# A change to a kernel

A Trainium2 kernel in Tile. Each change is traced through the code before it is run; then its result is given, and at the end why.

## The inputs

From the reference program:

~~~python
D_MODEL = 2048
BATCH = 1
SEQ = 256
DEPTH = 1
ATT_PATTERNS = ((128, 1), (512, 4), (2048, 16))
N_GROUPS_A = len(ATT_PATTERNS)
HEADS_PER_GROUP = 8
HEAD_DIM = 64
N_HEADS_A = N_GROUPS_A * HEADS_PER_GROUP
QKV_WIDTH_A = N_HEADS_A * HEAD_DIM
WIDTH_A = HEADS_PER_GROUP * HEAD_DIM
ATT_BLOCK = 128
N_REL_BUCKETS = 32
REL_MAX_DIST = 2048
NEG_INF = -1e30
CHUNK = 128
WIDTH_B = 768
N_GROUPS_B = 6
GROUP_B = WIDTH_B // N_GROUPS_B
WIDTH_C = 768
SSM_GROUP = 16
N_GROUPS_C = WIDTH_C // SSM_GROUP
SSM_STATE = 64
DT_MIN = 1e-3
DT_MAX = 1e-1
N_BRANCH = 3
D_FF = -(-8 * D_MODEL // (3 * 256)) * 256
ALPHA = (2 * DEPTH) ** 0.25
BETA = (8 * DEPTH) ** -0.25
IN_SPLIT = (QKV_WIDTH_A, QKV_WIDTH_A, QKV_WIDTH_A, 2 * WIDTH_B, WIDTH_C, N_BRANCH * D_MODEL)
IN_COLS = sum(IN_SPLIT)
kernel_name = 'hybrid_dilated_attn_gmlp_s5_deepnorm'
_first_inputs = setup_inputs
_narrow_inputs = setup_inputs
~~~

The reference program's inputs, by name, type and shape:

~~~text
x: float32 [1, 256, 2048]
w_in: float32 [1, 2048, 13056]
b_in: float32 [1, 13056]
rel_bias: float32 [32, 24]
sgu_ln_g: float32 [1, 768]
sgu_ln_b: float32 [1, 768]
w_s: float32 [1, 6, 128, 128]
b_s: float32 [1, 6, 128]
lam_re: float32 [1, 48, 64]
lam_im: float32 [1, 48, 64]
log_dt: float32 [1, 48]
b_re: float32 [1, 48, 64, 16]
b_im: float32 [1, 48, 64, 16]
c_re: float32 [1, 48, 16, 64]
c_im: float32 [1, 48, 16, 64]
d_skip: float32 [1, 768]
w_glu: float32 [1, 768, 768]
b_glu: float32 [1, 768]
w_pa: float32 [1, 512, 2048]
w_pb: float32 [1, 768, 2048]
w_pc: float32 [1, 768, 2048]
w_o: float32 [1, 2048, 2048]
ln1_g: float32 [1, 2048]
ln1_b: float32 [1, 2048]
w_ffn_in: float32 [1, 2048, 11264]
w_ffn_out: float32 [1, 5632, 2048]
ln2_g: float32 [1, 2048]
ln2_b: float32 [1, 2048]
~~~

## The kernel

This version passes the check below. Parts that the changes do not touch are left out, as marked.

~~~python
import math
from contextlib import ExitStack
import numpy as np
import concourse.bass as bass
import concourse.tile as tile
from concourse import mybir
from concourse._compat import with_exitstack
F32 = mybir.dt.float32
F32R = mybir.dt.float32r
I32 = mybir.dt.int32
AF = mybir.ActivationFunctionType
ALU = mybir.AluOpType
D = 2048
S = 256
H = 8
KD = D // 128
NF = 44
ALPHA = 2.0 ** 0.25
EPS = 1e-5
NEG = -1e30
L_TAB = 13 * 127
NJ = 24
C_UC, C_Q, C_K, C_G2, C_ZU, C_G01, C_GLU, C_DS = 0, 6, 18, 30, 46, 52, 84, 90
@with_exitstack
def hybrid_layer(ctx: ExitStack, tc: tile.TileContext, d: dict, out: bass.AP):
    nc = tc.nc
    const = ctx.enter_context(tc.tile_pool(name="const", bufs=1))
    sb = ctx.enter_context(tc.tile_pool(name="sb", bufs=1))
    psp = ctx.enter_context(tc.tile_pool(name="psp", bufs=1, space=bass.MemoryType.PSUM))
    dram = ctx.enter_context(tc.tile_pool(name="dram", bufs=1, space=bass.MemoryType.DRAM))
    V, A, G, T = nc.vector, nc.scalar, nc.gpsimd, nc.tensor
    RAW_BUFS, HL_BUFS, AHEAD = 4, 4, 3
    def bank(tag="mm"):
        return psp.tile([128, 512], F32, tag=tag, bufs=4, name=f"ps_{tag}")
    def tmp(n=512):
        if n <= 256:
            t = sb.tile([128, 256], F32, tag="t1", bufs=6, name="tmp1")
        else:
            t = sb.tile([128, 512], F32, tag="t2", bufs=6, name="tmp2")
        return t[:, :n]
    def s6(shape, dt, name):
        return sb.tile(shape, dt, tag="s6", bufs=11, name=name)
    def copy_split(hi, lo, src, scale=1.0):
        A.activation(hi, src, AF.Copy, scale=scale)
        if scale == 1.0:
            V.tensor_tensor(lo, src, hi.bitcast(F32), op=ALU.subtract)
        else:
            V.scalar_tensor_tensor(lo, src, scale, hi.bitcast(F32), op0=ALU.mult, op1=ALU.subtract)
    class Unit:
        def __init__(self, src, k, n, mm, post=None, before=None, uses=1, home=None, fence=False):
            self.src, self.k, self.n = src, k, n
            self.mm, self.post, self.before = mm, post, before
            self.uses, self.home, self.fence = uses, home, fence
    units = []
    marks = {}
    def wide_mm(ps, h, l, act, k0, js, total):
        for j in js:
            k = k0 + j
            a = act(k)
            last = k == total - 1
            T.matmul(ps, lhsT=h[:, j * 128:(j + 1) * 128], rhs=a, start=k == 0, stop=last)
            T.matmul(ps[:, 0:256], lhsT=l[:, j * 128:(j + 1) * 128], rhs=a[:, 0:256],
                     start=False, stop=last, skip_group_check=True)
    def wide(srcs, kk, act, post, before=None, st=None, only=None):
        st = {} if st is None else st
        total = kk * len(srcs)
        def mk(u):
            def mm(h, l):
                if u == 0:
                    st["ps"] = bank()
                wide_mm(st["ps"], h, l, act, u * kk, range(kk), total)
            return mm
        for u, src in enumerate(srcs):
            if only is None or u == only:
                last = u == len(srcs) - 1
                units.append(Unit(src, kk, 128, mk(u), (lambda: post(st["ps"])) if last else None,
                                  before if u == 0 else None))
    def quad(items, act, hook=None, homes=None):
        sts = [{} for _ in items]
        held = []
        for i, (srcs, post) in enumerate(items):
# ... lines 82 to 84 left out
            def mm(h, l, i=i):
                held.append((h, l))
                if i == 3:
                    for q in range(2):
                        for e in range(4):
                            hook(q, e)
                            if q == 0:
                                sts[e]["ps"] = bank()
                            wide_mm(sts[e]["ps"], *held[e], act, 0, range(4 * q, 4 * q + 4), 16)
                    hook(2, 0)
            units.append(Unit(srcs[0], 8, 128, mm, uses=0, home=homes[i], fence=True))
        for i, (srcs, post) in enumerate(items):
            wide(srcs, 8, act, post, st=sts[i], only=1)
    def tall_mm(ps, h, l, act, k0, kk, n, t, total):
        for j in range(kk):
            k = k0 + j
            a = act(k)
            hs, ls = h[:, j * n:(j + 1) * n], l[:, j * n:(j + 1) * n]
            ah, al = a[:, t * 128:(t + 1) * 128], a[:, 256 + t * 128:256 + (t + 1) * 128]
            T.matmul(ps[:, :n], lhsT=ah, rhs=hs, start=k == 0, stop=False)
            T.matmul(ps[:, :n], lhsT=ah, rhs=ls, start=False, stop=False)
            T.matmul(ps[:, :n], lhsT=al, rhs=hs, start=False, stop=k == total - 1)
    def tall(srcs, kk, n, act, post, before=None, late=None):
        st = {}
        total = kk * len(srcs)
        first_held = len(srcs) - HL_BUFS if late else len(srcs)
        held = []
        def mk(u):
            def mm(h, l):
                if u == 0:
                    st["ps"] = [bank(), bank()]
                if u < first_held:
                    for t in range(2):
                        tall_mm(st["ps"][t], h, l, act, u * kk, kk, n, t, total)
                    return
                held.append((h, l))
                if u == len(srcs) - 1:
                    for t in range(2):
                        for i, (hh, ll) in enumerate(held):
                            tall_mm(st["ps"][t], hh, ll, act, (first_held + i) * kk, kk, n, t, total)
                            late(t, i)
                        post(st["ps"], t)
            return mm
        for u, src in enumerate(srcs):
            last = u == len(srcs) - 1
            units.append(Unit(src, kk, n, mk(u), (lambda: post(st["ps"])) if last and not late else None,
                              before if u == 0 else None,
                              uses=1 if u < first_held else HL_BUFS if last else 0))
    tasks = []
    def spawn(gen, rate=1, first=False):
        tasks.append((gen, rate, first))
        return gen
    def step_tasks(first):
        for it in list(tasks):
            for _ in range(it[1] if it[2] == first else 0):
                try:
                    next(it[0])
                except StopIteration:
                    tasks.remove(it)
                    break
    deferred = []
    def later(fn):
        deferred.append([fn, 1])
    def run_deferred():
        for it in list(deferred):
            if it[1] == 0:
                deferred.remove(it)
                it[0]()
            else:
                it[1] -= 1
    def finish(g):
        for it in list(tasks):
            if it[0] is g:
                for _ in g:
                    pass
                tasks.remove(it)
    with tc.manual_schedule():
        xT = sb.tile([128, KD, 512], F32R, tag="t32", bufs=1, name="xT")
        raws, hl = {}, {}
        def raw_tile():
            return sb.tile([128, 1024], F32, tag="raw", bufs=RAW_BUFS, name="raw")
        def load(n):
            u = units[n]
            r = raw_tile()
            nc.sync.dma_start(r[:, :u.k * u.n], u.src)
            raws[n] = r
        def split_h(n):
            u = units[n]
            m = u.k * u.n
            if u.home:
                h, l = u.home()
            else:
                h = sb.tile([128, 1024], F32R, tag="wh", bufs=HL_BUFS, name="wh")
                l = sb.tile([128, 1024], F32R, tag="wl", bufs=HL_BUFS, name="wl")
            A.activation(h[:, :m], raws[n][:, :m], AF.Copy)
            hl[n] = (h, l)
        def split_l(n):
            m = units[n].k * units[n].n
            h, l = hl[n]
            V.tensor_tensor(l[:, :m], raws.pop(n)[:, :m], h[:, :m].bitcast(F32), op=ALU.subtract)
        pos = {}
        def advance(ahead):
            seq = pos["seq"]
            while True:
                m = pos["h"]
                if m < pos["load"] and seq[m][1] < pos["n"] + 1 + ahead and (
                        units[seq[m][0]].home or pos["live"] < HL_BUFS):
                    split_h(seq[m][0])
                    pos["h"] += 1
                    pos["live"] += 0 if units[seq[m][0]].home else 1
                elif not top_up():
                    break
        def top_up():
            seq = pos["seq"]
            if pos["load"] < len(seq) and pos["load"] - pos["l"] < RAW_BUFS:
                load(seq[pos["load"]][0])
                pos["load"] += 1
                return True
            return False
        def remainders():
            while pos["l"] < pos["h"]:
                split_l(pos["seq"][pos["l"]][0])
                pos["l"] += 1
                top_up()
        s5 = {}
        bcol = const.tile([128, 96], F32, name="bcol")
        ident = const.tile([128, 128], F32, name="ident")
        def actx(k):
            return xT[:, k, :]
        def wb(i):
            return [d["w_b"][i, :, u * 8:(u + 1) * 8, :].rearrange("p k c -> p (k c)") for u in range(2)]
        def add_bias(ps, col, dst, scale=1.0):
            t = tmp(256)
            A.activation(t, ps[:, 256:512], AF.Identity, bias=bcol[:, col:col + 1], scale=scale)
            if scale == 1.0:
                V.tensor_tensor(dst, ps[:, 0:256], t, op=ALU.add)
            else:
                V.scalar_tensor_tensor(dst, ps[:, 0:256], scale, t, op0=ALU.mult, op1=ALU.add)
        big = {}
        def post_uc(c):
            def post(ps):
                if c == 0:
                    big["uT"] = s6([128, 6, 256], F32, "uT")
                add_bias(ps, C_UC + c, big["uT"][:, c, :])
                if c == 5:
                    spawn(s5_block(0), 3)
                    spawn(tables())
            return post
        def post_qk(nm, c, col, scale):
            def post(ps):
                if c % 6 == 0:
                    big[nm, c // 6] = s6([128, 6, 256], F32, f"{nm}{c // 6}")
                add_bias(ps, col + c, big[nm, c // 6][:, c % 6, :], scale)
            return post
        def load_row(nm, g, n):
            def before():
                big["row"] = tmp(n)
                nc.sync.dma_start(big["row"], d[nm][g * n:(g + 1) * n].partition_broadcast(128))
            return before
        def post_v(g):
            def post(ps):
                bv = big["row"]
                for t in range(2):
                    if g == 0:
                        big["v", t] = s6([128, 1536], F32, f"v{t}")
                    V.tensor_tensor(big["v", t][:, g * 512:(g + 1) * 512], ps[t], bv, op=ALU.add)
                if g == 2:
                    marks["att"] = spawn(attention(), first=True)
            return post
        def before_z():
            big["z0"] = sb.tile([128, 16, 256], F32, tag="t16", bufs=1, name="z0")
        def post_zu(c):
            def post(ps):
                add_bias(ps, C_ZU + c, big["z0"][:, c, :])
            return post
        def z0v(t):
            return big["z0"][:, 6 + 3 * t:9 + 3 * t, :].rearrange("p a b -> p (a b)")
        def post_zv(g):
            def post(ps):
                for t in range(2):
                    A.activation(z0v(t)[:, g * 384:(g + 1) * 384], ps[t][:, :384], AF.Copy)
                if g == 1:
                    finish(marks["att"])
                    marks["gmlp"] = spawn(gmlp())
            return post
        def s5_setup():
            P = s5["P"]
            PI = sb.tile([128, NJ], I32, tag="s5i", bufs=1, name="s5i")
            keep = const.tile([128, 3, NJ, 2], F32, name="s5keep")
            bm = s6([128, 2, NJ, 32], F32, "bm")
            bb = s6([128, 2, NJ, 32], F32, "bb")
            tmpb = s6([128, 2, NJ, 32], F32, "bbt")
            nc.sync.dma_start(bm, d["b_s5"])
            s5["keep"] = keep
            free = list(range(39, 2, -1))
            lr, li, ldt = P[:, 0, :], P[:, 1, :], P[:, 2, :]
            def new():
                return P[:, free.pop(), :]
            pt = new()
            def ts(o, a, s1, s2, op0, op1=None):
                if op1 is None:
                    G.tensor_scalar(o, a, s1, None, op0=op0)
                else:
                    G.tensor_scalar(o, a, s1, s2, op0=op0, op1=op1)
            def tt(o, a, b, op):
                G.tensor_tensor(o, a, b, op=op)
            def stt(o, a, s, b, op0, op1):
                ts(pt, a, s, None, op0)
                tt(o, pt, b, op1)
            MAGIC = 12582912.0
# ... lines 295 to 325 left out
            for _ in range(4):
                yield
            s, c = new(), new()
            V.tensor_scalar(s, q, 1.0 / math.factorial(13), None, op0=ALU.mult)
            V.tensor_scalar(c, q, 1.0 / math.factorial(16), None, op0=ALU.mult)
            for n in (14, 12, 10, 8, 6, 4, 2):
                V.scalar_tensor_tensor(c, c, (-1.0) ** (n // 2) / math.factorial(n), q, op0=ALU.add, op1=ALU.mult)
                if n > 2:
                    V.scalar_tensor_tensor(s, s, (-1.0) ** ((n - 4) // 2) / math.factorial(n - 3),
                                           r if n == 4 else q, op0=ALU.add, op1=ALU.mult)
            yield
            cm, sn = new(), new()
            V.scalar_tensor_tensor(sn, c, 1.0, s, op0=ALU.add, op1=ALU.mult)
# ... lines 339 to 357 left out
            tt(ci, ci, n2, ALU.mult)
            s5["cm"] = s6([128, 2, NJ, 32], F32, "cm")
            nc.sync.dma_start(s5["cm"], d["c_s5"])
            for _ in range(3):
                yield
            bc = [128, NJ, 32]
            crb, cib = cr.unsqueeze(2).to_broadcast(bc), ci.unsqueeze(2).to_broadcast(bc)
            for e, (p, m, op) in ((G, (0, 1, ALU.subtract)), (V, (1, 0, ALU.add))):
                e.tensor_tensor(bb[:, p], bm[:, p], crb, op=ALU.mult)
                e.tensor_tensor(tmpb[:, p], bm[:, m], cib, op=ALU.mult)
                e.tensor_tensor(bb[:, p], bb[:, p], tmpb[:, p], op=op)
                yield
            yield
            bbT = s6([128, 6, 2, 128], F32, "bbT")
            for c3 in range(3):
                ps = bank("sd")
# ... lines 374 to 380 left out
        def s5_block(b):
            if b == 0:
                for g in [marks["s5"]]:
                    finish(g)
                cm = s5["cm"]
                A.activation(cm[:, 1].rearrange("p j h -> p (j h)"), cm[:, 1].rearrange("p j h -> p (j h)"),
                             AF.Copy, scale=-1.0)
            uT, bbT, keep = big["uT"], s5["bbT"], s5["keep"]
            X = sb.tile([128, NJ, 2, 128], F32, tag="x24", bufs=1, name="X")
            s5["X"] = X
            Xq = X.rearrange("p (c jj) r t -> p c jj r t", jj=4)
            for cp in range(3):
                for jj in range(4):
                    pq, p0 = bank("sd"), 32 * jj
                    for c2 in range(2):
                        for ri in range(2):
                            c = 2 * cp + c2
                            u = uT[p0:p0 + 32, c, :].rearrange("p (r i) -> p r i", r=4)
                            o = (c2 * 2 + ri) * 128
                            T.matmul(pq[:, o:o + 128], lhsT=bbT[p0:p0 + 32, c, ri, :],
                                     rhs=u[:, :, 32 * b:32 * b + 32],
                                     start=True, stop=True, tile_position=(p0, 0))
                    A.activation(Xq[:, 2 * cp:2 * cp + 2, jj], pq.rearrange("p (c r t) -> p c r t", c=2, r=2),
                                 AF.Copy)
                    if jj % 2:
                        yield
            t1 = sb.tile([128, NJ, 2], F32, tag="sc", bufs=2, name="t1")
            t2 = sb.tile([128, NJ, 2], F32, tag="sc", bufs=2, name="t2")
            st = keep[:, 2]
            def col(t):
                return (t % 4) * 32 + t // 4
            for t in range(128):
                if t == 0:
                    if b == 0:
                        continue
                    prev = st
                else:
                    prev = X[:, :, :, col(t - 1)]
                cur = X[:, :, :, col(t)]
                G.tensor_tensor(t1, keep[:, 0], prev, op=ALU.mult)
                G.tensor_tensor(t2, keep[:, 1], prev[:, :, ::-1], op=ALU.mult)
                G.tensor_tensor(cur, cur, t1, op=ALU.add)
                G.tensor_tensor(cur, cur, t2, op=ALU.add)
            if b == 0:
                G.tensor_copy(st, X[:, :, :, col(127)])
        def s5_out(b):
            uT, X, cm = big["uT"], s5["X"], s5["cm"]
            for c in range(6):
                ps = bank("sd")
                for jj in range(4):
                    j = 4 * c + jj
                    for ri in range(2):
                        T.matmul(ps[32 * jj:32 * jj + 32, 0:128], lhsT=cm[:, ri, j, :], rhs=X[:, j, ri, :],
                                 start=ri == 0, stop=ri == 1, tile_position=(0, 32 * jj))
                u = uT[:, c, :].rearrange("p (r i) -> p r i", r=4)[:, :, 32 * b:32 * b + 32]
                V.scalar_tensor_tensor(u, u, bcol[:, C_DS + c:C_DS + c + 1],
                                       ps[:, 0:128].rearrange("p (r i) -> p r i", r=4), op0=ALU.mult, op1=ALU.add)
                yield
            if b == 0:
                spawn(s5_block(1), 3)
            else:
                for c in range(6):
                    if c % 3 == 0:
                        big["yc", c // 3] = s6([128, 3, 512], F32R, f"yc{c // 3}")
                    y = big["yc", c // 3][:, c % 3, :]
                    A.activation(uT[:, c, :], uT[:, c, :], AF.Gelu_apprx_tanh)
                    copy_split(y[:, 0:256], y[:, 256:512], uT[:, c, :])
                    if c % 2:
                        yield
        def act_yc(k):
            return big["yc", k // 3][:, k % 3, :]
        def act_yc2(k):
            return big["yc2", k // 3][:, k % 3, :]
        def post_glu(c):
            def post(ps):
                if c % 3 == 0:
                    big["yc2", c // 3] = s6([128, 3, 512], F32R, f"yc2{c // 3}")
                s = tmp(256)
                add_bias(ps, C_GLU + c, s)
                A.activation(s, s, AF.Tanh, scale=0.5)
                def rest():
                    V.scalar_tensor_tensor(s, s, 1.0, big["uT"][:, c, :], op0=ALU.add, op1=ALU.mult)
                    y = big["yc2", c // 3][:, c % 3, :]
                    copy_split(y[:, 0:256], y[:, 256:512], s, 0.5)
                later(rest)
            return post
        def tables():
            rel = sb.tile([33, 24], F32, tag="rel", bufs=1, name="rel")
            nc.sync.dma_start(rel[0:32, :], d["rel"])
            V.memset(rel[32:33, :], 1.0)
            tb = s6([8, 12, 127], F32, "tb")
            tb2 = tmp(127)[0:8]
            oh = s6([33, 1524], F32, "oh")
            nc.sync.dma_start(oh, d["oh"][:, 0:1524])
            oh2 = tmp(127)[0:33]
            nc.sync.dma_start(oh2, d["oh"][:, 1524:1651])
            for _ in range(5):
                yield
            for blk in range(4):
                ps = bank("sd")
                n = 4 if blk < 3 else 1
                for i in range(n):
                    m = blk * 4 + i
                    g = 0 if m < 7 else 1 + (m - 7) % 2
                    src = oh[:, m * 127:(m + 1) * 127] if m < 12 else oh2
                    T.matmul(ps[0:8, i * 128:i * 128 + 127], lhsT=rel[:, g * 8:(g + 1) * 8], rhs=src,
                             start=True, stop=True)
                if blk < 3:
                    V.tensor_copy(tb[:, blk * 4:blk * 4 + n, :],
                                  ps[0:8].rearrange("p (a b) -> p a b", b=128)[:, :, 0:127])
                else:
                    V.tensor_copy(tb2, ps[0:8, 0:127])
            s1 = dram.tile([8, L_TAB], F32, name="tab1")
            s2 = dram.tile([8, 64, L_TAB], F32, name="tab2")
            nc.sync.dma_start(s1[:, 0:1524], tb.rearrange("p a b -> p (a b)"))
            nc.sync.dma_start(s1[:, 1524:1651], tb2)
            for _ in range(4):
                yield
            for h2 in range(4):
                nc.sync.dma_start(s2[2 * h2:2 * h2 + 2],
                                  s1[2 * h2:2 * h2 + 2].unsqueeze(1).to_broadcast([2, 64, L_TAB]))
                yield
            big["tab"] = s2
        def load_bias(h, t):
            bt = tmp()
            a = big["tab"][h]
            for rr in range(2):
                rq = 2 * t + rr
                for half, blk in ((0, 3 - rq), (1, 7 + 2 * (1 - rr))):
                    src = bass.AP(tensor=a.tensor, offset=a.offset + blk * 127 + 63,
                                  ap=[[L_TAB - 1, 64], [127, 4], [1, 64]])
                    nc.sync.dma_start(bt[rr * 64:(rr + 1) * 64, half * 256:half * 256 + 256]
                                      .rearrange("p (a b) -> p a b", a=4), src)
            return bt
        def attention():
            order = [(hp, e) for hp in range(4) for e in range(2)]
            big["ya"] = [s6([128, 2, 512], F32R, f"ya{i}") for i in range(2)]
            nxt = [load_bias(0, t) for t in range(2)]
            yield
            pT = [[big["z0"][:, 12 + 2 * t:14 + 2 * t, :].rearrange("p a b -> p (a b)") for t in range(2)], None]
            def values(hp):
                ya = bank("sd")
                for t in range(2):
                    for c in range(4):
                        g = max(0, c - 1)
# ... lines 526 to 531 left out
                y = big["ya"][hp // 2][:, hp % 2, :]
                copy_split(y[:, 0:256], y[:, 256:512], ya[:, 0:256])
            for n, (hp, e) in enumerate(order):
                if n and e == 0:
# ... lines 536 to 542 left out
                for t in range(2):
                    for g in range(3):
# ... lines 545 to 549 left out
                        else:
                            o = lg[t][:, 256:512].rearrange("p (a g i) -> p a g i", a=2, g=2)[:, :, g - 1, :]
                            T.matmul(o, lhsT=qa, rhs=ka[:, t * 128:(t + 1) * 128], start=True, stop=True)
                yield
                pn = [tmp(256), tmp(256)]
                sm = [sb.tile([128, 4], F32, tag="sm", bufs=4, name="sm") for _ in range(2)]
                for t in range(2):
                    V.tensor_tensor_reduce(p[t], lg[t], p[t], -1.0, 3.0e38, ALU.add, ALU.min, sm[t][:, 0:1])
                    A.activation(p[t], p[t], AF.Exp, bias=sm[t][:, 0:1], scale=-1.0, accum_out=sm[t][:, 1:2])
                for t in range(2):
                    V.reciprocal(sm[t][:, 2:3], sm[t][:, 1:2])
# ... lines 561 to 563 left out
                    V.tensor_scalar(p[t][:, 0:256], p[t][:, 0:256], sm[t][:, 2:3], None, op0=ALU.mult)
                yield
                pt = [bank("sd"), bank("sd")]
                for t in range(2):
# ... lines 568 to 570 left out
                if e == 1:
                    pT[1] = [tmp(), tmp()]
                for t in range(2):
                    A.activation(pT[e][t], pt[t], AF.Copy)
                yield
            values(3)
        def gmlp():
            row = [tmp(384) for _ in range(2)]
            big["gm"] = s6([128, 2, 768], F32, "gm")
            mask = tmp()
            wms = []
            for g in range(2):
# ... lines 583 to 586 left out
            def load_w(g):
                wms.append(tmp())
                nc.sync.dma_start(wms[g], d["ws"][g])
            for g in range(3):
                load_w(g)
            yield
            big["zu"] = s6([128, 6, 256], F32, "zu")
            zv = big["zv"] = s6([128, 2, 768], F32, "zv")
            for t in range(2):
                for g in range(2):
                    z = z0v(t)[:, g * 384:(g + 1) * 384]
                    V.tensor_tensor(z, z, row[g], op=ALU.add)
                yield
            for t in range(2):
                A.activation(zv[:, t, :], z0v(t), AF.Gelu_apprx_tanh)
            st = sb.tile([128, 2, 2, 6], F32, tag="sm2", bufs=1, name="st")
            mv = sb.tile([128, 2, 2], F32, tag="sm3", bufs=1, name="mv")
            rs = sb.tile([128, 2], F32, tag="sm4", bufs=1, name="rs")
            for i in range(2):
                A.activation(big["zu"][:, 3 * i:3 * i + 3, :], big["z0"][:, 3 * i:3 * i + 3, :], AF.Gelu_apprx_tanh)
            yield
            for t in range(2):
                for g in range(2):
                    V.bn_stats(st[:, t, g, :], zv[:, t, g * 384:(g + 1) * 384])
                V.bn_aggr(mv[:, t, :], st[:, t].rearrange("p a b -> p (a b)"))
                yield
            rstd(mv[:, :, 1], rs, 2)
            yield
            for t in range(2):
                V.tensor_scalar(zv[:, t, :], zv[:, t, :], mv[:, t, 0:1], rs[:, t:t + 1],
                                op0=ALU.subtract, op1=ALU.mult)
                yield
            gm = big["gm"]
            for t in range(2):
                V.tensor_tensor(zv[:, t, :], zv[:, t, :], gm[:, 0, :], op=ALU.mult)
                yield
                V.tensor_tensor(zv[:, t, :], zv[:, t, :], gm[:, 1, :], op=ALU.add)
                yield
            bs = s6([128, 6, 256], F32, "bs")
            nc.sync.dma_start(bs, d["b_s"].rearrange("g t -> (g t)").partition_broadcast(128))
            for g in range(3, 5):
                load_w(g)
            def mask_w(g):
                V.tensor_tensor(wms[g], wms[g], mask, op=ALU.mult)
            for g in range(2):
                mask_w(g)
                yield
            for g in range(6):
                wm = wms[g]
# ... lines 636 to 638 left out
                for s in range(2):
                    T.matmul(ps[:, 0:256], lhsT=zv[:, s, g * 128:(g + 1) * 128], rhs=wm[:, s * 256:(s + 1) * 256],
                             start=s == 0, stop=s == 1)
                yield
                if g % 3 == 0:
                    big["yb", g // 3] = s6([128, 3, 512], F32R, f"yb{g // 3}")
                V.tensor_tensor(bs[:, g, :], ps[:, 0:256], bs[:, g, :], op=ALU.add)
                V.tensor_tensor(bs[:, g, :], bs[:, g, :], big["zu"][:, g, :], op=ALU.mult)
                if g < 4:
                    mask_w(g + 2)
                yield
                y = big["yb", g // 3][:, g % 3, :]
                copy_split(y[:, 0:256], y[:, 256:512], bs[:, g, :])
        eps = const.tile([128, 2], F32, name="eps")
        for i in range(2):
            G.memset(eps[:, i:i + 1], (EPS, 4 * EPS)[i])
        def rstd(var, out, n, i=0):
            w = sb.tile([128, 4, 2], F32, tag="nw", bufs=2, name="nw")
            v, r, t, y = (w[:, i, :n] for i in range(4))
            A.activation(r, var, AF.Sqrt, bias=eps[:, i:i + 1])
            V.tensor_scalar(v, var, (EPS, 4 * EPS)[i], None, op0=ALU.add)
            V.reciprocal(y, r)
            V.tensor_tensor(t, y, y, op=ALU.mult)
            V.tensor_tensor(t, t, v, op=ALU.mult)
            V.tensor_scalar(t, t, -0.5, 1.5, op0=ALU.mult, op1=ALU.add)
            V.tensor_tensor(out, y, t, op=ALU.mult)
        def gate(f, b):
            if b < 2:
                return big["gx"][:, f % 6, :]
            return big["g2", f // 6][:, f % 6, :]
        def post_gate(f, b):
            def post(ps):
                if (f, b) == (0, 0):
                    big["gx"] = s6([128, 6, 256], F32, "gx")
                if b == 2 and f % 6 == 0:
                    big["g2", f // 6] = s6([128, 6, 256], F32, f"g2{f // 6}")
                s = gate(f, b)
                add_bias(ps, (C_G2 + f) if b == 2 else C_G01 + 2 * f + b, s)
                later(lambda: A.activation(s, s, AF.Tanh, scale=0.5))
            return post
        def act_p(k):
            if k < 4:
                return big["ya"][k // 2][:, k % 2, :]
            if k < 10:
                return big["yb", (k - 4) // 3][:, (k - 4) % 3, :]
            return act_yc2(k - 10)
        def p_unit(f, b, before=None):
            k0, k1 = ((0, 4), (4, 10), (10, 16))[b]
            st = {}
            def mm(h, l):
                st["ps"] = o = bank()[:, 0:256]
                for j in range(k1 - k0):
                    a = act_p(k0 + j)
                    hs, ls = h[:, j * 128:(j + 1) * 128], l[:, j * 128:(j + 1) * 128]
                    T.matmul(o, lhsT=hs, rhs=a[:, 0:256], start=j == 0, stop=False)
                    T.matmul(o, lhsT=hs, rhs=a[:, 256:512], start=False, stop=False)
                    T.matmul(o, lhsT=ls, rhs=a[:, 0:256], start=False, stop=j == k1 - k0 - 1)
            def post():
                if (f, b) == (0, 0):
                    big["mab"] = sb.tile([128, 16, 256], F32, tag="t16", bufs=1, name="mab")
                if b == 2 and f % 3 == 0:
                    big["m", f // 3] = s6([128, 3, 512], F32R, f"m{f // 3}")
                g, m = gate(f, b), big["mab"][:, f, :]
                V.scalar_tensor_tensor(g if b else m, g, 1.0, st["ps"], op0=ALU.add, op1=ALU.mult)
                if b:
                    (G if b == 2 else V).tensor_tensor(m, m, g, op=ALU.add)
                if b == 2:
                    y = big["m", f // 3][:, f % 3, :]
                    later(lambda: copy_split(y[:, 0:256], y[:, 256:512], m))
            units.append(Unit(d["w_p"][f, :, k0:k1, :].rearrange("p k c -> p (k c)"), k1 - k0, 128, mm, post, before))
        def act_m(k):
            return big["m", k // 3][:, k % 3, :]
        def residual(g, ps, t, x, z, scale):
            V.scalar_tensor_tensor(z, x, scale, ps, op0=ALU.mult, op1=ALU.add)
            V.bn_stats(big["st"][:, t, g, :], z)
        def zcols(t, g):
            return big["z"][:, t, g * 512:(g + 1) * 512]
        def load_res(g):
            def before():
                if g == 0:
                    big["z"] = sb.tile([128, 2, D], F32, tag="t16", bufs=1, name="z")
                    big["st"] = sb.tile([128, 2, 4, 6], F32, tag="lnst", bufs=1, name="lnst")
                if g == 1:
                    ln1_load()
                big["x"] = [tmp(), tmp()]
                for t in range(2):
                    nc.sync.dma_start(big["x"][t], d["x_tok"][t * 128:(t + 1) * 128, g * 512:(g + 1) * 512])
            return before
        def post_o(g):
            def post(ps, t=None):
                for e in range(2) if t is None else [t]:
                    residual(g, ps[e], e, big["x"][e], zcols(e, g), 2 * ALPHA)
                if t is not None:
                    norm_stats(t, 1)
                    ln1_norm(V, t, 0)
                    for c in range(1, 3):
                        ln1_norm(G, t, c)
            return post
        def late_o(t, i):
            pass
        def norm_stats(t, i=0):
            mv = sb.tile([128, 4], F32, tag="sm", bufs=4, name="mv")
            V.bn_aggr(mv[:, 0:2], big["st"][:, t].rearrange("p a b -> p (a b)"))
            rstd(mv[:, 1:2], mv[:, 2:3], 1, i)
            V.scalar_tensor_tensor(mv[:, 3:4], mv[:, 0:1], -1.0, mv[:, 2:3], op0=ALU.mult, op1=ALU.mult)
            big["mv", t] = mv
        def norm(eng, t, c, wg, wb_):
            z, mv = zcols(t, c), big["mv", t]
            if eng is V:
                u = tmp()
                V.scalar_tensor_tensor(u, z, mv[:, 0:1], wg, op0=ALU.subtract, op1=ALU.mult)
                V.scalar_tensor_tensor(z, u, mv[:, 2:3], wb_, op0=ALU.mult, op1=ALU.add)
            else:
                A.activation(z, z, AF.Identity, scale=mv[:, 2:3], bias=mv[:, 3:4])
                G.tensor_tensor(z, z, wg, op=ALU.mult)
                G.tensor_tensor(z, z, wb_, op=ALU.add)
        def ln1_load():
            big["ln1"] = [s6([128, 3, 512], F32, "ln1") for _ in range(3)]
            for i, nm in enumerate(("ln1_g", "ln1_b")):
                for c in range(4):
                    nc.sync.dma_start(ln1_w(i, c), d[nm][c * 512:(c + 1) * 512].partition_broadcast(128))
        def ln1_w(i, c):
            m = i * 4 + c
            return big["ln1"][m // 3][:, m % 3, :]
        def ln1_norm(eng, t, c):
            norm(eng, t, c, ln1_w(0, c), ln1_w(1, c))
        def ln1_turn(t, c):
            if "x1T" not in big:
                big["x1T"] = sb.tile([128, KD, 512], F32R, tag="t32", bufs=1, name="x1T")
            ps = bank("sd")
            for k in range(4):
                T.transpose(ps[:, k * 128:(k + 1) * 128], zcols(t, c)[:, k * 128:(k + 1) * 128], ident)
            big["turn", t, c] = ps
        def ln1_split(t, c):
            y = big["x1T"][:, c * 4:c * 4 + 4, :]
            copy_split(y[:, :, t * 128:(t + 1) * 128], y[:, :, 256 + t * 128:256 + (t + 1) * 128],
                       big["turn", t, c].rearrange("p (k t) -> p k t", k=4))
        def ln1_hook(q, e):
            todo = {(0, 0): [(0, 0), (1, 0)], (0, 1): [(0, 1)], (0, 2): [(0, 2)], (0, 3): [(1, 1)],
                    (1, 0): [(0, 3)], (1, 1): [(1, 2)], (1, 2): [(1, 3)]}
            for t, c in todo.get((q, e), ()):
                ln1_turn(t, c)
                ln1_split(t, c)
            if q == 0 and e in (1, 2):
                ln1_norm(V, e - 1, 3)
            if (q, e) == (0, 3):
                advance(5)
                remainders()
        def home_x24(i):
            def home():
                if i == 0:
                    big["pre"] = sb.tile([128, 3, 2, 1024], F32R, tag="x24", bufs=1, name="pre")
                return big["pre"][:, i, 0, :], big["pre"][:, i, 1, :]
            return home
        def home_s6():
            return s6([128, 1024], F32R, "preh"), s6([128, 1024], F32R, "prel")
        def act_x1(k):
            return big["x1T"][:, k, :]
        def h_tile(f):
            if f < 12:
                if f == 0:
                    big["h0"] = sb.tile([128, 12, 512], F32R, tag="x24", bufs=1, name="h0")
                return big["h0"][:, f, :]
            i = (f - 12) // 3
            if (f - 12) % 3 == 0 and ("h", i) not in big:
                big["h", i] = s6([128, 3, 512], F32R, f"h{i}")
            return big["h", i][:, (f - 12) % 3, :]
        def act_h(k):
            return big["h0"][:, k, :] if k < 12 else big["h", (k - 12) // 3][:, (k - 12) % 3, :]
        def sum_halves(ps):
            s = tmp(256)
            A.activation(s, ps[:, 256:512], AF.Copy)
            V.tensor_tensor(s, ps[:, 0:256], s, op=ALU.add)
            return s
        def post_f1(f, up):
            def post(ps):
                s = sum_halves(ps)
                if not up:
                    w = tmp(256)
                    A.activation(w, s, AF.Tanh, scale=0.5)
                    V.scalar_tensor_tensor(w, w, 1.0, s, op0=ALU.add, op1=ALU.mult)
                    big["silu"] = w
                else:
                    w = big["silu"]
                    V.tensor_tensor(w, w, s, op=ALU.mult)
                    y = h_tile(f)
                    copy_split(y[:, 0:256], y[:, 256:512], w, 0.5)
            return post
        def post_f2(g):
            def post(ps, t=None):
                if (g, t) == (0, None):
                    big["st"] = sb.tile([128, 2, 4, 6], F32, tag="lnst", bufs=1, name="lnst")
                for e in range(2) if t is None else [t]:
                    residual(g, ps[e], e, zcols(e, g), zcols(e, g), ALPHA)
                if t is not None:
                    norm_stats(t)
                    for c in range(4):
                        ln2_norm(G if t == 0 and c else V, t, c)
            return post
        def ln2_load():
            w = sb.tile([128, 2, D], F32, tag="t32", bufs=1, name="ln2w")
            for i, nm in enumerate(("ln2_g", "ln2_b")):
                nc.sync.dma_start(w[:, i, :], d[nm].partition_broadcast(128))
            big["ln2"] = w
        def ln2_norm(eng, t, c):
            w, sl = big["ln2"], slice(c * 512, (c + 1) * 512)
            norm(eng, t, c, w[:, 0, sl], w[:, 1, sl])
            orows = out.rearrange("(i r) c -> r i c", r=4)
            nc.sync.dma_start(orows[2 * t:2 * t + 2, :, sl], zcols(t, c))
        quad([(wb(c), post_uc(c)) for c in range(4)], actx)
        for c in range(4, 6):
            wide(wb(c), 8, actx, post_uc(c))
        for c in range(12):
            wide(wb(6 + c), 8, actx, post_qk("q", c, C_Q, 0.125))
        for c in range(12):
            wide(wb(18 + c), 8, actx, post_qk("k", c, C_K, 1.0))
        for g in range(3):
            tall([d["w_v"][g, i].rearrange("p k c -> p (k c)") for i in range(8)], 2, 512, actx, post_v(g),
                 before=load_row("b_v", g, 512))
        for c in range(6):
            wide(wb(46 + c), 8, actx, post_zu(c), before=before_z if c == 0 else None)
        for g in range(2):
            tall([d["w_zv"][g, i].rearrange("p k c -> p (k c)") for i in range(8)], 2, 384, actx, post_zv(g))
        def gates(f, b):
            wide(wb(30 + f if b == 2 else 52 + 2 * f + b), 8, actx, post_gate(f, b))
        def glu(c):
            wide([d["w_glu"][c].rearrange("p k c -> p (k c)")], 6, act_yc, post_glu(c),
                 before=(lambda: finish(marks["y1"])) if c == 0 else None)
        marks["a"] = len(units)
        gates(0, 0)
        for b in range(2):
            for f in range(16):
                if f < 15:
                    gates(f + 1, b)
                else:
                    gates(0, b + 1)
                p_unit(f, b, (lambda: finish(marks["gmlp"])) if (f, b) == (0, 1) else None)
        for f in range(1, 14):
            gates(f, 2)
        marks["glu"] = len(units)
        for c in range(6):
            glu(c)
        for f in range(14, 16):
            gates(f, 2)
        for f in range(16):
            p_unit(f, 2)
        for g in range(4):
            if g == 3:
                marks["o3"] = len(units)
            tall([d["w_o"][g, i].rearrange("p k c -> p (k c)") for i in range(8)], 2, 512, act_m, post_o(g),
                 before=load_res(g), late=late_o if g == 3 else None)
        f1 = []
        marks["f1"] = len(units)
        for f in range(NF):
            for up in range(2):
                f1.append(([d["w_f1"][2 * f + up, :, u * 8:(u + 1) * 8, :].rearrange("p k c -> p (k c)")
                            for u in range(2)], post_f1(f, up)))
        quad(f1[:4], act_x1, hook=ln1_hook, homes=[home_x24(i) for i in range(3)] + [home_s6])
        for srcs, post in f1[4:]:
            wide(srcs, 8, act_x1, post)
        for g in range(4):
            tall([d["w_f2"][g, i].rearrange("p k c -> p (k c)") for i in range(22)], 2, 512, act_h, post_f2(g),
                 before=ln2_load if g == 0 else None, late=(lambda t, i: None) if g == 3 else None)
        Y0, Y1 = marks["a"], marks["glu"] - 8
        def load_x(i):
            r = raw_tile()
            nc.sync.dma_start(r, d["xT"][:, i * 4:(i + 1) * 4, :].rearrange("p k t -> p (k t)"))
            return r
        def split_x(i, r):
            rv = r.rearrange("p (k t) -> p k t", k=4)
            y = xT[:, i * 4:(i + 1) * 4, :]
            copy_split(y[:, :, 0:256], y[:, :, 256:512], rv)
        s5["P"] = sb.tile([128, 40, NJ], F32, tag="x24", bufs=1, name="s5p")
        nc.gpsimd.dma_start(s5["P"][:, 0:3, :], d["s5p"])
        nc.gpsimd.dma_start(bcol, d["bcol"])
        nc.gpsimd.dma_start(ident, d["ident"])
        r0 = load_x(0)
        load(0)
        r1 = load_x(1)
        r2 = load_x(2)
        split_x(0, r0)
        split_h(0)
        split_l(0)
        split_x(1, r1)
        load(1)
        r3 = load_x(3)
        G.tensor_scalar(bcol[:, C_Q:C_Q + 12], bcol[:, C_Q:C_Q + 12], 0.125, None, op0=ALU.mult)
        split_x(2, r2)
        split_h(1)
        split_l(1)
        split_x(3, r3)
        seq = [(m, m) for m in range(len(units))]
        first = marks["f1"]
        early = [(first + i, marks["o3"]) for i in range(4)]
        pos.update(load=2, h=2, l=2, live=2, seq=seq[:marks["o3"]] + early + seq[marks["o3"]:first] + seq[first + 4:])
        marks["s5"] = spawn(s5_setup())
        for n, u in enumerate(units):
            pos["n"] = n
            if not u.fence:
                advance(AHEAD)
            if n not in hl or n in raws or u.uses != 1:
                remainders()
            if u.before:
                u.before()
            u.mm(*hl.pop(n))
            pos["live"] -= u.uses
            if n == Y0:
                spawn(s5_out(0), 3)
            if n == Y1:
                marks["y1"] = spawn(s5_out(1), 2)
            step_tasks(True)
            if u.post:
                u.post()
            run_deferred()
            step_tasks(False)
            if not u.fence:
                remainders()
_OUT = (S, D)
def _bucket(dist):
    max_exact = 16
    dd = np.maximum(dist, 1).astype(np.float32)
    scale = (32 - max_exact) / math.log(2048 / max_exact)
    large = max_exact + (np.log(dd / max_exact) * scale).astype(np.int32)
    large = np.minimum(large, 31)
    return np.where(dist < max_exact, dist, large).astype(np.int32)
def _one_hot():
    oh = np.zeros((33, 13, 127), np.float32)
    y = np.arange(127)
    for m in range(13):
        g, dl = (0, m - 3) if m < 7 else (1 + (m - 7) % 2, (m - 7) // 2 - 1)
        dil = (1, 4, 16)[g]
        dist = -4 * (y - 63) - dl
        ok = (dist >= 0) & (dist % dil == 0) & (dist <= 128 * dil)
        b = _bucket(np.maximum(dist, 0))
        oh[b[ok], m, y[ok]] = 1.0
        oh[32, m, ~ok] = NEG
    return oh.reshape(33, 13 * 127)
def _perm(a, axis):
    a = np.moveaxis(a, axis, 0)
    a = a.reshape((64, 4) + a.shape[1:]).swapaxes(0, 1).reshape(a.shape)
    return np.moveaxis(a, 0, axis)
def _lay_out(inp):
    g = {n: np.asarray(a) for n, a in inp.items()}
    o = {}
    x = _perm(g["x"][0], 0)
    o["x_tok"] = x
    o["xT"] = x.T.reshape(KD, 128, S).transpose(1, 0, 2)
    w, b = g["w_in"][0], g["b_in"][0]
    def ftiles(a):
        k, n = a.shape
        return a.reshape(k // 128, 128, n // 128, 128).transpose(2, 1, 0, 3)
    def ktiles(a, n, kk):
        k, m = a.shape
        return a.reshape(k // (128 * kk), kk, 128, m // n, n).transpose(3, 0, 2, 1, 4)
    q, k, v, zu, zv, uc = (slice(0, 1536), slice(1536, 3072), slice(3072, 4608), slice(4608, 5376),
                           slice(5376, 6144), slice(6144, 6912))
    gl = [slice(6912 + i * D, 6912 + (i + 1) * D) for i in range(3)]
    g01 = np.stack([ftiles(w[:, gl[0]]), ftiles(w[:, gl[1]])], 1).reshape(32, 128, KD, 128)
    o["w_b"] = np.concatenate([ftiles(w[:, s]) for s in (uc, q, k, gl[2], zu)] + [g01])
    b01 = np.stack([b[gl[0]].reshape(16, 128), b[gl[1]].reshape(16, 128)], 1).reshape(32, 128)
    o["bcol"] = np.concatenate([b[s].reshape(-1, 128) for s in (uc, q, k, gl[2], zu)] + [b01] +
                               [g["b_glu"][0].reshape(6, 128), g["d_skip"][0].reshape(6, 128)]).T
    o["w_v"] = ktiles(w[:, v], 512, 2)
    o["w_zv"] = ktiles(w[:, zv], 384, 2)
    o["b_v"], o["b_zv"] = b[v], b[zv]
    o["w_glu"] = ftiles(g["w_glu"][0])
    o["w_p"] = np.concatenate([ftiles(g[n][0]) for n in ("w_pa", "w_pb", "w_pc")], axis=2)
    o["w_o"] = ktiles(g["w_o"][0], 512, 2)
    f1 = g["w_ffn_in"][0]
    ff = f1.shape[1] // 2
# ... lines 1009 to 1023 left out
    def states(a):
        return a.reshape(NJ, 2, 64).transpose(1, 2, 0).reshape(128, NJ)
    ldt = np.broadcast_to(g["log_dt"][0][:, None], (48, 64))
    o["s5p"] = np.stack([states(g["lam_re"][0]), states(g["lam_im"][0]), states(ldt)], 1)
    def block_diagonal(a):
        r = np.zeros((2, 64, NJ, 2, 16), np.float32)
        a = a.reshape(NJ, 2, 64, 16)
        for e in range(2):
            r[e, :, :, e, :] = a[:, e].transpose(1, 0, 2)
        return r.reshape(128, NJ, 32)
# ... lines 1034 to 1039 left out
def kernel(**inputs):
# ... lines 1041 to 1044 left out
    for n, a in _lay_out(inputs).items():
        arrays[f"in_{n}_dram"] = a
        d[n] = nc.dram_tensor(f"in_{n}_dram", a.shape, mybir.dt.from_np(a.dtype), kind="ExternalInput").ap()
    out = nc.dram_tensor("out_0_dram", _OUT, F32, kind="ExternalOutput").ap()
# ... lines 1049 to 1053 left out
~~~

## The check

Each version is built for the chip and then run in the instruction-level simulator with its race detector on. The run must end, and the outputs must be finite and agree with the reference within bounds. A version can fail by a data race, a semaphore race, a deadlock, NaN or inf, wrong values, a read of memory that it has not written, or a refusal by the build. The simulator fills memory that was never written with NaN and refuses most reads of bytes that still belong to an earlier tile. Tile gives a tile its slot at its first write; tiles of one tag take their slots in the order in which the code first writes them, while other ready work may be reordered; a deadlock over slots is found when the kernel is built.

## Change 1, to the kernel above

~~~diff
--- before.py
+++ after.py
@@ -443,10 +443,12 @@
                     if c % 3 == 0:
                         big["yc", c // 3] = s6([128, 3, 512], F32R, f"yc{c // 3}")
                     y = big["yc", c // 3][:, c % 3, :]
-                    A.activation(uT[:, c, :], uT[:, c, :], AF.Gelu_apprx_tanh)
+                    if c == 0:
+                        for i in range(2):
+                            A.activation(uT[:, 3 * i:3 * i + 3, :], uT[:, 3 * i:3 * i + 3, :], AF.Gelu_apprx_tanh)
+                        yield
                     copy_split(y[:, 0:256], y[:, 256:512], uT[:, c, :])
-                    if c % 2:
-                        yield
+                    yield
         def act_yc(k):
             return big["yc", k // 3][:, k % 3, :]
         def act_yc2(k):
@@ -455,14 +457,18 @@
             def post(ps):
                 if c % 3 == 0:
                     big["yc2", c // 3] = s6([128, 3, 512], F32R, f"yc2{c // 3}")
-                s = tmp(256)
+                if c == 0:
+                    big["gs"] = s6([128, 6, 256], F32, "gs")
+                s = big["gs"][:, c, :]
                 add_bias(ps, C_GLU + c, s)
-                A.activation(s, s, AF.Tanh, scale=0.5)
+                y = big["yc2", c // 3][:, c % 3, :]
                 def rest():
                     V.scalar_tensor_tensor(s, s, 1.0, big["uT"][:, c, :], op0=ALU.add, op1=ALU.mult)
-                    y = big["yc2", c // 3][:, c % 3, :]
-                    copy_split(y[:, 0:256], y[:, 256:512], s, 0.5)
-                later(rest)
+                    later(lambda: copy_split(y[:, 0:256], y[:, 256:512], s, 0.5))
+                def tanh():
+                    A.activation(s, s, AF.Tanh, scale=0.5)
+                    later(rest)
+                later(tanh)
             return post
         def tables():
             rel = sb.tile([33, 24], F32, tag="rel", bufs=1, name="rel")
@@ -899,7 +905,7 @@
         for g in range(4):
             tall([d["w_f2"][g, i].rearrange("p k c -> p (k c)") for i in range(22)], 2, 512, act_h, post_f2(g),
                  before=ln2_load if g == 0 else None, late=(lambda t, i: None) if g == 3 else None)
-        Y0, Y1 = marks["a"], marks["glu"] - 8
+        Y0, Y1 = marks["a"], marks["glu"] - 15
         def load_x(i):
             r = raw_tile()
             nc.sync.dma_start(r, d["xT"][:, i * 4:(i + 1) * 4, :].rearrange("p k t -> p (k t)"))
@@ -945,7 +951,7 @@
             if n == Y0:
                 spawn(s5_out(0), 3)
             if n == Y1:
-                marks["y1"] = spawn(s5_out(1), 2)
+                marks["y1"] = spawn(s5_out(1))
             step_tasks(True)
             if u.post:
                 u.post()
~~~

### Trace

1. Hunks in diff order.
   - `s5_out`: six Gelu calls on `uT[:, c, :]` become two calls on `uT[:, 3 * i:3 * i + 3, :]` at c == 0, followed by a yield. Every c now yields. This touches `uT` and the `yc` tiles (tag "s6").
   - `post_glu`: the `tmp(256)` scratch becomes a slice of a new "s6" tile `gs` [128, 6, 256]. Tanh, the multiply and `copy_split` become three chained `later` calls. This touches `gs`, `uT` and `yc2`.
   - `Y1`: moves from `marks["glu"] - 8` to `marks["glu"] - 15`.
   - Spawn of `s5_out(1)`: the rate drops from 2 to 1.

2. Gelu merging. Do both calls see finished `uT` columns? The loop with `V.scalar_tensor_tensor(u, u, ...)` runs c = 0..5 and completes before the `else` branch, so all six columns are written in code order before the first Gelu. Each call reads and writes 3 × 256 = 768 fp32 per partition, SBUF to SBUF on ScalarE, with in-place identical patterns. `copy_split` at c = 0 reads column 0 after both calls. Tile tracks these read-after-write pairs, so this closes.

3. Does `s5_out(1)` still finish in time? Its yields are six in the matmul loop, one after Gelu and six after the copies, 13 in all. From unit glu−15 at one step per unit, that is 14 resumptions, the last falling at glu−2. Even if it were late, `finish(marks["y1"])` runs as the `before` of the first glu unit and drains it. `yc` is therefore complete before `act_yc` is read.

4. Is glu−15 too early for `s5["X"]` of block 1? `s5_out(0)` is spawned at Y0 = `marks["a"]` with rate 3, and at its end it spawns `s5_block(1)` with rate 3, which has six yields. These take only a few units after Y0. Between Y0 and glu lie 2 gate units, 32 × (2 + 1) units of the b = 0, 1 loop, and 26 units of `gates(f, 2)` for f = 1..13. The code of `s5_block(1)` is thus issued long before glu−15. Runtime waits on the scan are Tile's.

5. Slots of "s6" (11) around glu. `ya` is last read in the b = 0 projections and `yb` in the b = 1 projections; `gx` ends with b = 1. The last p_unit of b = 1 is before glu−26. At glu the live tiles are `uT`, `yc` × 2, `g2` × 3, `gs` and `yc2` × 2, nine in all. Later, p_unit(f, 2) writes six `m` tiles, by which time `uT`, `yc` and `gs` have had their last reads in code order: `yc2` 2 + `g2` 3 + `m` 6 = 11 at most, and `g2[0]` ends after f = 5. No allocation waits for a tile whose last reader comes later in code. A slot deadlock is not visible here.

6. New `gs` bytes. At c == 0 `big["gs"]` is set, and `s = big["gs"][:, c, :]` is first written by `add_bias(ps, C_GLU + c, s)` and then read by Tanh. Columns are distinct per c, the closures bind c, s and y per `post` call, and all six writes precede their own reads. Operands are SBUF fp32, except `ps`, the single PSUM input of VectorE. This is legal.

7. Now the deferral chain. How many units pass between `post` and `copy_split`? `later` appends `[fn, 1]`; `run_deferred` walks `list(deferred)`, decrements an entry at 1, and runs an entry at 0. An entry appended from within a running function is not in the copied list. For a glu post at unit N:
   - N: `later(tanh)` is appended, then run_deferred takes it 1 → 0.
   - N+1: tanh runs and appends `rest` at 1.
   - N+2: `rest` 1 → 0.
   - N+3: `rest` runs and appends the copy at 1.
   - N+4: the copy 1 → 0.
   - N+5: `copy_split` is issued.
   Previously Tanh ran at N, with the multiply and the copy at N+1.

8. Where do the readers stand? `glu(c)` passes one source, so it is one unit; c = 0..5 occupy glu+0..glu+5. `gates(14, 2)` and `gates(15, 2)` use `wb(...)`, which returns two sources, so they occupy glu+6..glu+9. `p_unit(0, 2)` appends one unit, at glu+10.
   Copies by c: c = 0 at glu+5, c = 3 at glu+8, c = 4 at glu+9, c = 5 at glu+10.

9. Order inside unit glu+10. The driver runs `u.mm(*hl.pop(n))`, then `step_tasks(True)`, `u.post()`, and only then `run_deferred()`. `p_unit(0, 2)` has k0, k1 = 10, 16, and its mm loops j = 0..5 over `act_p(10 + j)`, that is `act_yc2(j)`. For j = 5 this is `big["yc2", 1][:, 2, :]`. Its two halves are the `hi` and `lo` outputs of the c = 5 `copy_split`, issued later in the same unit. Could anything else write that slice earlier? `yc2[1]` is otherwise written only for c = 3 (slice 0) and c = 4 (slice 1). Could `before` drain it? Its default is None for `p_unit(f, 2)`, and `finish` affects tasks, not `deferred`. No line closes this.

10. Consequence. The matmul with `rhs=a[:, 0:256]` at j = 5 precedes the write of that slice in the traced program. Tile derives dependencies from access order, so it makes a write-after-read edge: the copy waits for the matmul, and nothing makes the matmul wait for the copy. The tile already has its slot from the c = 3 copy at glu+8, so the read does not become a slot cycle. The bytes at slice 2 are unwritten by this tile and belong to whatever used that slot earlier. The simulator refuses such a read. For f = 1 the slice is already written, so only the first projection unit is hit, on every schedule.

11. Weighing. The task retiming, the Gelu merge and the slot pressure all close. The off-by-one in the chain, with the copy at glu+10 after the mm of glu+10, is certain. Stale bytes would also give wrong values for f = 0, but the refused read is met first. The forecast is a failure by a read of data the tile has not written.

Verdict before the run: it reads memory that it has not written, or goes out of bounds (chance of passing: 4 in 100).

### Result

The version read memory that it had not written, or went out of bounds.

~~~text
RuntimeError: Attempt to read data for sbuf tensor yc21_7719 (id: 947) accessed memory that's potentially conflicting with
  - yb1_5036 (line 42, id: 580)
~~~

## Trying a fix

Steps 7 to 10 found it: `yc21_7719` (id 947) is `big["yc2", 1]`, read at slice 2 in glu+10 before its copy. `yb1_5036` (id 580, line 42) is the earlier owner of those bytes. The last copy must be issued by glu+9, so its wait entry is shortened.

~~~diff
--- before.py
+++ after.py
@@ -465,5 +465,5 @@
                 def rest():
                     V.scalar_tensor_tensor(s, s, 1.0, big["uT"][:, c, :], op0=ALU.add, op1=ALU.mult)
-                    later(lambda: copy_split(y[:, 0:256], y[:, 256:512], s, 0.5))
+                    deferred.append([lambda: copy_split(y[:, 0:256], y[:, 256:512], s, 0.5), 0])
                 def tanh():
                     A.activation(s, s, AF.Tanh, scale=0.5)
~~~

An entry appended at 0 inside `rest` is absent from the copied list, so it runs one unit later. The c = 5 copy then falls at glu+9, before the matmuls of glu+10; other columns come earlier. No tile or space is added: nine "s6" tiles around the glu units, eleven at most later. The order of first writes stays. The margin is one unit, and code order suffices for Tile; a hidden slot fault is the remaining risk. Chance of passing: 93 in 100.

The patched version passed the check.

The pass confirms that issuing the c = 5 copy at glu+9, before the matmuls of glu+10, is enough; the patched version was not run on a chip. This cures the fault, since the write now precedes its reader in the traced order. It gives up one unit of spacing between the multiply and the copy, and leaves a margin of one unit. The printed lines show no other place to mend.

## Why change 1 failed

The rule is that Tile takes its dependencies from the order in which the code issues the accesses. A write issued after its reader cannot feed it, and the reader gets no wait for it. The order of the calls in the code and the message show it at work here.

The original kernel was protected by its single `later`, which put the c = 5 copy at glu+6. A chip would be harmed: nothing makes the matmul wait for the later copy, so an earlier tile's bytes enter the first projection (not run).

The trace in hindsight. Steps 7 to 9 decided it, and their counts hold on recounting. Step 10's earlier tenant is now named: `yb1`. The patched version keeps the merged Gelu calls, the `gs` tile, the 13 yields at rate 1 and the `Y1` shift, so in the simulator the points of steps 2, 3, 4 and 5 are harmless there; a chip was not run. No deciding step rested on left-out lines.

To carry over. When a change splits deferred work into chained callbacks, count the units until the last callback issues its write, and compare with the unit whose matmuls read it, including whether the driver runs the matmuls before the deferred list.
